# A change to a kernel

A Trainium2 kernel in raw Bass. Each change is traced through the code before it is run; then its result is given, and at the end why.

## The inputs

From the reference program:

~~~python
D_MODEL = 1024
BATCH = 1
SEQ = 1024
DEPTH = 2
DEC_BATCH = 8
DEC_SEQ = 4
PAST_LEN = 2048
PAGE_SIZE = 128
N_EVEN = (DEPTH + 1) // 2
N_ODD = DEPTH // 2
H_A = 4
DK_A = D_MODEL // 16
DV_A = D_MODEL // 8
CHUNK_RET = 128
H_B = 4
DH_B = D_MODEL // 16
DV_B = 2 * DH_B
Q_BLOCK = 128
H_C = 4
DK_C = D_MODEL // 8
DV_C = D_MODEL // 4
GATE_RANK = 16
GATE_TAU = 16.0
CHUNK_GLA = 64
D_FF = ((8 * D_MODEL // 3 + 127) // 128) * 128
CONV_W = 3
ROPE_THETA = 10000.0
EPS = 1e-6
AB_WIDTHS = (H_A * DK_A, H_A * DK_A, H_A * DV_A, H_A * DV_A, H_B * 2 * DH_B, H_B * 2 * DH_B, H_B * DV_B)
MIX_AB = H_A * DV_A + H_B * DV_B
C_WIDTHS = (H_C * DK_C, H_C * DK_C, H_C * DV_C, H_C * DV_C, GATE_RANK)
MIX_C = H_C * DV_C
kernel_name = 'hybrid_retention_diffattn_gla_convffn_step'
~~~

The reference program's inputs, by name, type and shape:

~~~text
x_prompt: float32 [1, 1024, 1024]
x_sample: float32 [8, 4, 1024]
cache_k: float32 [1, 160, 128, 4, 128]
cache_v: float32 [1, 160, 128, 4, 128]
state_ret: float32 [1, 8, 4, 64, 128]
state_gla: float32 [1, 8, 4, 128, 256]
state_conv: float32 [2, 8, 2, 5632]
page_table: int32 [8, 16]
c_prompt: float32 [1, 1024]
c_sample: float32 [8, 1024]
w_ada: float32 [2, 1024, 6144]
b_ada: float32 [2, 6144]
g_pre_mix: float32 [2, 1024]
g_post_mix: float32 [2, 1024]
g_pre_ffn: float32 [2, 1024]
g_post_ffn: float32 [2, 1024]
w_in_ab: float32 [1, 1024, 3072]
w_out_ab: float32 [1, 1024, 1024]
lam_q1: float32 [1, 64]
lam_k1: float32 [1, 64]
lam_q2: float32 [1, 64]
lam_k2: float32 [1, 64]
g_diff: float32 [1, 128]
w_in_c: float32 [1, 1024, 3088]
w_gate_c: float32 [1, 16, 512]
b_gate_c: float32 [1, 512]
g_gla: float32 [1, 256]
w_out_c: float32 [1, 1024, 1024]
w_up: float32 [2, 1024, 5632]
conv_w: float32 [2, 3, 5632]
conv_b: float32 [2, 5632]
w_down: float32 [2, 2816, 1024]
~~~

## The kernel

This version passes the check below. Parts that the changes do not touch are left out, as marked.

~~~python
from contextlib import ExitStack
import numpy as np
import concourse.bass as bass
from concourse import mybir
F32 = mybir.dt.float32
F32R = mybir.dt.float32r
I32 = mybir.dt.int32
ALU = mybir.AluOpType
ACT = mybir.ActivationFunctionType
AX = mybir.AxisListType
LN_EXP = "natural_log_exp_and_others"
P = 128
D = 1024
KB = D // P
SEQ = 1024
NB = 8
NS = 4
TS = NB * NS
T = SEQ + TS
NT = 3
TT = T // NT
PT = SEQ - 2 * TT
# ... lines 23 to 30 left out
FB = 22
# ... lines 32 to 37 left out
C9 = 1 + NB
# ... lines 39 to 57 left out
class Kit:
    def __init__(self, nc, stack, tag, spare=None):
        self.nc, self.stack, self.tag, self.spare, self.used = nc, stack, tag, spare, 0
    def sb(self, name, shape, dt=F32):
        n = int(np.prod(shape[1:]))
        if self.spare is not None and dt != F32R and self.used + n <= self.spare.shape[1]:
            view = self.spare[0:shape[0], self.used:self.used + n]
            self.used += n
            if dt != F32:
                view = view.bitcast(dt)
            names = "abcd"[:len(shape) - 1]
            return view.rearrange(f"p ({' '.join(names)}) -> p {' '.join(names)}",
                                  **dict(zip(names[1:], shape[2:]))) if len(shape) > 2 else view
        return self.stack.enter_context(self.nc.sbuf_tensor(f"{self.tag}_{name}", shape, dt))
    def ps(self, name, shape, dt=F32):
        return self.stack.enter_context(self.nc.psum_tensor(f"{self.tag}_{name}", shape, dt))
    taken = []
    def sem(self, name):
        Kit.taken.append(self.nc.alloc_semaphore(f"{self.tag}_{name}"))
        return Kit.taken[-1]
def recycle_semaphores(nc):
    nc.clear_and_free_semaphores(Kit.taken)
    Kit.taken = []
    with nc.Block():
        pass
class Seq:
    def __init__(self, eng, sem):
        self.eng, self.sem, self.n, self.base = eng, sem, 0, 0
    def link(self, ins):
        ins.then_inc(self.sem, 1)
        self.n += 1
        self.eng.wait_ge(self.sem, self.base + self.n)
        return ins
def cols(t, name, table=CONST):
    a, b = table[name]
    return t[:, a:b]
def third(ap, n):
    return ap[:, :, n * TT:(n + 1) * TT]
def bc(ap, shape):
    return ap.to_broadcast(shape)
# ... lines 98 to 100 left out
        landed = k.sem("landed")
# ... lines 102 to 137 left out
        self.nc, self.g, self.w_ada, self.first = nc, g, w_ada, first
        self.w = [k.sb(f"ada_w{i}", [P, KB, UA]) for i in range(2)]
        self.rows = k.sb("ada_rows", [P, UA])
        self.acc = k.ps("ada_acc", [P, UA])
        self.turned_rows = k.ps("ada_turned", [P, BA, P])
        self.landed = [k.sem(f"ada_landed{i}") for i in range(2)]
# ... lines 144 to 162 left out
    def take(self, act, n):
        act.wait_ge(self.multiplied, n + 1)
        act.wait_ge(self.turned, n + 1)
        self.nc.scalar.activation(self.rows[:], self.acc[:], ACT.Copy).then_inc(self.taken, 1)
# ... lines 167 to 172 left out
    def add(self, dve, n):
        dve.wait_ge(self.turned, n + 2)
        parts = self.turned_rows[:].rearrange("p j (t c) -> p j c t", t=4)[:, :, 0:C9, :]
        out = self.g.mod[:].rearrange("p l b c -> p (l b) c")[:, bass.ds((n + self.first) * BA, BA), :]
        self.nc.vector.tensor_reduce(out=out, in_=parts, axis=AX.X, op=ALU.add).then_inc(self.added, 1)
# ... lines 178 to 182 left out
        for part in parts:
# ... lines 184 to 194 left out
        c_in, zeroed, silu, dv = k.sem("c_in"), k.sem("zeroed"), k.sem("silu"), k.sem("dv")
# ... lines 196 to 229 left out
NP = 6
W = T // NP
# ... lines 232 to 234 left out
def stage_norm(nc, g, tag, spare, y, post, pre, x_in, x_out):
    with ExitStack() as stack:
        k = Kit(nc, stack, tag, spare)
        x = [k.sb(f"x{n}", [P, KB, W]) for n in range(NP)]
        NSL = 3
        sq = [k.sb(f"sq{z}", [P, KB, W]) for z in range(NSL)]
        hf = [k.sb(f"hf{z}", [P, KB, W]) for z in range(NSL)]
        root = [k.sb(f"root{z}", [P, W]) for z in range(NSL)]
        rstd = [k.sb(f"rstd{z}", [P, W]) for z in range(NSL)]
        ss = [k.ps(f"ss{z}", [P, 512]) for z in range(NSL)]
        x_landed = [k.sem(f"x_landed{n}") for n in range(NP)]
        x_stored, squared, summed, logged, rooted, dv, scaled, hid = (
            k.sem(s) for s in ("x_stored", "squared", "summed", "logged", "rooted", "dve", "scaled", "hi"))
# ... lines 248 to 259 left out
        def mod(spec, off):
            l, part = spec
            return g.mod[:, l, (part + off) * KB:(part + off + 1) * KB, :]
        def sample_mod(spec, off):
            return bc(mod(spec, off)[:, :, 1:C9].rearrange("p b (c t) -> p b c t", t=1), [P, KB, NB, NS])
        def sample_cols(t):
            return t[:, :, PW:W].rearrange("p b (c t) -> p b c t", t=NS)
        def prompt_cols(n):
            return W if n < NP - 1 else PW
        @block.vector
        def _(dve):
            chain = Seq(dve, dv)
            def add_to_x(j, n):
                ys, pc = piece(y, n), prompt_cols(n)
# ... lines 274 to 281 left out
                if n == NP - 1:
                    sy, sx = sample_cols(ys), sample_cols(x[n])
# ... lines 284 to 318 left out
        def _(act):
            nc.scalar.preload_act_table_set(LN_EXP)
            def square(j, kind, n):
                if kind == "y":
                    src = piece(y, n)
                else:
                    src = x[n][:]
                    if y is None:
                        act.wait_ge(x_landed[n], 16)
                    else:
                        act.wait_ge(dv, at[("x", n)])
                if j >= NSL:
                    act.wait_ge(summed, j - NSL + 1)
                nc.scalar.activation(sq[j % NSL][:], src, ACT.Square).then_inc(squared, 1)
            def reciprocal_root(j):
                act.wait_ge(summed, j + 1)
                if j >= NSL:
                    act.wait_ge(rooted, j - NSL + 1)
                nc.scalar.activation(root[j % NSL][:], ss[j % NSL][:, 0:W], ACT.Ln, scale=1.0 / D,
                                     bias=g.eps[:, 0:1]).then_inc(logged, 1)
                act.wait_ge(logged, j + 1)
                if j >= NSL:
                    act.wait_ge(dv, at[("rstd", j - NSL)])
                nc.scalar.activation(rstd[j % NSL][:], root[j % NSL][:], ACT.Exp, scale=-0.5).then_inc(rooted, 1)
            def scale_and_shift(n):
                pc = prompt_cols(n)
                act.wait_ge(dv, at[("h", n)])
                for b in range(KB):
                    last = nc.scalar.activation(hf[n % NSL][:, b, 0:pc], hf[n % NSL][:, b, 0:pc], ACT.Identity,
                                                scale=mod(pre, 1)[:, b, 0:1], bias=mod(pre, 0)[:, b, 0:1])
# ... lines 349 to 380 left out
def split_units(nc, pool, g, n_pairs, st, hi, lo, landed, made, freed, free_at, pool_chain):
    def split(i, u):
        pool.wait_ge(landed[u], i * 16 + 16)
        pool.wait_ge(freed, free_at(i, u))
        shape = [P, st[u].shape[1]]
# ... lines 386 to 400 left out
def stage_linear(nc, g, tag, w, sections):
    n_units = sum(s[0] for s in sections)
    with ExitStack() as stack:
        k = Kit(nc, stack, tag)
        st = [k.sb(f"st{i}", [P, UW]) for i in range(2)]
        hi = [k.sb(f"hi{i}", [P, UW], F32R) for i in range(2)]
        lo = [k.sb(f"lo{i}", [P, UW], F32R) for i in range(2)]
        acc = [k.ps(f"acc{i}", [P, NT, 512]) for i in range(2)]
        landed = [k.sem(f"landed{i}") for i in range(2)]
        made, used, taken, pc = k.sem("made"), k.sem("used"), k.sem("taken"), k.sem("pool")
# ... lines 411 to 442 left out
        def _(act):
# ... lines 444 to 446 left out
            for count, evacuate, store in sections:
                with act.Fori(at // 2, (at + count) // 2) as i:
                    for u in range(2):
                        act.wait_ge(used, i * 2 + (u + 3))
                        evacuate(i * 2 + (u - at), acc[u][:, :, 0:TT]).then_inc(taken, 1)
                        if store is not None:
                            act.wait_ge(taken, i * 2 + (u + 3))
                            dst, src = store(i * 2 + (u - at))
# ... lines 455 to 459 left out
class State:
    def __init__(self, nc, stack):
        def sb(name, shape, dt=F32):
            return stack.enter_context(nc.sbuf_tensor(name, shape, dt))
        self.const = sb("const", [P, NCONST])
        self.vec = sb("vec", [P, NVEC])
        self.ones = sb("ones", [P, P])
        self.eps = sb("eps", [P, 1])
        self.lam = sb("lam", [P, 2])
        self.mod = sb("mod", [P, 2, NMOD, C9])
# ... lines 470 to 480 left out
def stage_project(nc, g, tag, spare, w, rotated, plain, dst, w_ada=None, ada_first=0):
    (n_rot, rot_out), (n_plain, plain_out) = rotated, plain
    passes = n_rot + n_plain
    with ExitStack() as stack:
        k = Kit(nc, stack, tag, spare)
        GU = KB * GW
        st = [k.sb(f"st{i}", [P, GU]) for i in range(2)]
        hi = [k.sb(f"hi{i}", [P, GU], F32R) for i in range(2)]
        lo = [k.sb(f"lo{i}", [P, GU], F32R) for i in range(2)]
        NR = 3
        res = [k.sb(f"res{i}", [P, GW]) for i in range(NR)]
        acc = [k.ps(f"acc{i}", [P, 512]) for i in range(NR)]
        landed = [k.sem(f"landed{i}") for i in range(2)]
        stored = [k.sem(f"stored{i}") for i in range(NR)]
        made, used, summed, pc = k.sem("made"), k.sem("used"), k.sem("summed"), k.sem("pool")
        ready, turned, copied = k.sem("ready"), k.sem("turned"), k.sem("copied")
        if n_rot:
            xc = k.sb("xc", [P, GW])
            xs = k.sb("xs", [P, GW])
# ... lines 500 to 562 left out
        def _(dve):
# ... lines 564 to 566 left out
            if n_rot:
                with dve.Fori(0, n_rot) as i:
                    for q in range(DEPTH):
# ... lines 570 to 588 left out
                        nc.vector.tensor_tensor(res[q % NR][0:r], xc[0:r], xs[0:r], ALU.add).then_inc(ready, 1)
# ... lines 590 to 600 left out
        def _(act):
            split_first(nc, act, None, st, hi, lo, landed, made, pc)
            for s in range(NR):
                act.sem_inc(stored[s], 16)
            act.sem_inc(copied, 2)
            act.sem_inc(turned, NR)
            act.sem_inc(ready, NR)
            if w_ada is not None:
                ada.start_scalar(act)
            def finish(i, rotate):
# ... lines 611 to 613 left out
                for q in range(DEPTH):
# ... lines 615 to 621 left out
                    if not rotate:
                        act.wait_ge(summed, i * DEPTH + (q + 1 + DEPTH))
                        act.wait_ge(stored[q % NR], (i * (DEPTH // NR) + (q // NR + 1)) * 16)
                        nc.scalar.activation(res[q % NR][0:r], acc[q % NR][0:r, 0:GW], ACT.Copy).then_inc(ready, 1)
# ... lines 626 to 629 left out
                    if rotate:
                        act.wait_ge(turned, i * DEPTH + (q + 1 + NR))
                        nc.scalar.activation(dst[:, bass.ds(i * 4 + 2 * u, 2), t * P:t * P + r],
                                             turn[q % 2][:, :, 0:r], ACT.Copy).then_inc(copied, 1)
            if n_rot:
                with act.Fori(0, n_rot) as i:
                    finish(i, True)
            with act.Fori(n_rot, passes) as i:
# ... lines 638 to 645 stand in the diff
        st = [k.sb(f"st{i}", [P, UW]) for i in range(2)]
        hi = [k.sb(f"hi{i}", [P, UW], F32R) for i in range(NSL)]
        lo = [k.sb(f"lo{i}", [P, UW], F32R) for i in range(NSL)]
# ... lines 649 to 677 stand in the diff
            sp.dma_start(conv_out, cout[:]).then_inc(cout_out, 16)
            sp.wait_ge(cout_out, 16)
        @block.gpsimd
        def _(pool):
            def split(i, u):
                pool.wait_ge(landed[u % 2], i * 48 + 16 * (u // 2 + 1))
                pool.wait_ge(used, i * 6 + (u + 1))
                nc.gpsimd.tensor_tensor(hi[u % NSL][:], st[u % 2][:], bc(g.ones[:, 0:1], [P, UW]),
                                        ALU.mult).then_inc(pc, 1)
                pool.wait_ge(pc, i * 6 + (u + 1))
# ... lines 688 to 712 stand in the diff
                for m in range(KB):
                    if m < 2:
                        pe.wait_ge(up_taken, up_at + (m - 1))
                    else:
                        pe.wait_ge(down_taken, down_at + (m - 1))
                    for n in range(NT):
                        last = three_passes(nc, acc[m % 2][:, n, 0:TT],
                                            lambda j: hi[(s0, s1)[j]][:, m * P:(m + 1) * P],
                                            lambda j: lo[(s0, s1)[j]][:, m * P:(m + 1) * P],
                                            lambda j: ghi[j][:, n * TT:(n + 1) * TT],
                                            lambda j: glo[j][:, n * TT:(n + 1) * TT], 2)
                    if m < KB - 1:
# ... lines 725 to 744 stand in the diff
                    c = n * 2 + x
# ... lines 746 to 753 stand in the diff
                    nc.scalar.activation(samples(up[x])[:, None, :, 0:2], cin[:, bass.ds(c, 1), :, :],
                                         ACT.Copy).then_inc(up_taken, 1)
                    act.wait_ge(up_taken, c + 1)
                    nc.scalar.activation(cout[:, bass.ds(c, 1), 0:2], up[x][:, None, SEQ:HIST], ACT.Copy)
                    nc.scalar.activation(cout[:, bass.ds(c, 1), 2:].rearrange("p o (b t) -> p o b t", t=2),
                                         samples(up[x])[:, None, :, NS:], ACT.Copy)
                    if not first:
                        act.wait_ge(lod if x == 0 else prod, n)
                    wv, bv = g.conv(l, c)
                    nc.scalar.activation(cv[x][:, 2:], up[x][:, 2:], ACT.Identity, scale=wv(2), bias=bv)\
                        .then_inc(affine, 1)
                act.wait_ge(conv[0], n + 1)
                nc.scalar.activation(cv[0][:, 2:], cv[0][:, 2:], ACT.Gelu_apprx_tanh).then_inc(gelued, 1)
                act.wait_ge(prod, n + 1)
                if down_used is not None:
                    act.wait_ge(used, down_used)
# ... lines 770 to 785 stand in the diff
                wv, _ = g.conv(l, n * 2 + x)
                dve.wait_ge(affine, n * 2 + (x + 1))
                nc.vector.scalar_tensor_tensor(out=cv[x][:, 2:], in0=up[x][:, 1:UC - 1], scalar=wv(1),
                                               in1=cv[x][:, 2:], op0=ALU.mult, op1=ALU.add).then_inc(tap, 1)
                dve.wait_ge(tap, n * 2 + (x + 1))
                nc.vector.scalar_tensor_tensor(out=cv[x][:, 2:], in0=up[x][:, 0:UC - 2], scalar=wv(0),
                                               in1=cv[x][:, 2:], op0=ALU.mult, op1=ALU.add).then_inc(conv[x], 1)
# ... lines 793 to 796 left out
            def low(n, j):
# ... lines 798 to 800 left out
                nc.vector.tensor_tensor(glo[j][:, SEQ:T].rearrange("p (b t) -> p b t", t=NS),
                                        samples(cv[0])[:, :, 2:],
                                        ghi[j][:, SEQ:T].bitcast(F32).rearrange("p (b t) -> p b t", t=NS),
                                        ALU.subtract).then_inc(lod, 1)
            def add(i, m, first_used):
                if m < KB - 1:
                    dve.wait_ge(down_summed, i * 7 + (m - 6))
                else:
                    dve.wait_ge(used, first_used)
                ym = by_thirds(y[:, m:m + 1, :])
                nc.vector.tensor_tensor(ym, ym, acc[m % 2][:, :, 0:TT], ALU.add).then_inc(down_taken, 1)
            for n in range(2):
                taps(n, 0)
                taps(n, 1)
# ... lines 815 to 821 stand in the diff
                taps(i * 2, 1)
                add(i, 2, u)
                add(i, 3, u)
                gate(i * 2)
                for m in range(4, KB):
                    add(i, m, u)
                low(i * 2, 0)
                taps(i * 2 + 1, 0)
                taps(i * 2 + 1, 1)
# ... lines 831 to 837 stand in the diff
GP = NPG // PG
def load_pages(sp, ids, q, cache):
    return [sp.value_load(ids[0:1, bass.ds(q * NPG + j, 1)], min_val=0, max_val=cache.shape[0] - 1) for j in range(NPG)]
def load_page(sp, cache, page, order, dst, j):
    return sp.dma_start(dst[:, j:j + 1], cache[bass.ds(page, 1)].rearrange(order))
def stage_retention(nc, g, qkT, rot, val, o, state_in, state_out, sstate_out, pages, ids, cache_k, kt):
    with ExitStack() as stack:
# ... lines 845 to 852 left out
        S = k.sb("S", [P, 2, DV])
# ... lines 854 to 858 left out
        summed, deltaed, stated, copied = (k.sem(x) for x in ("summed", "deltaed", "stated", "copied"))
# ... lines 860 to 864 left out
        def _(sp):
# ... lines 866 to 875 left out
            sp.dma_start(state_out, S[:]).then_inc(state_stored, 16)
            sp.wait_ge(state_stored, 16)
        @block.scalar
        def _(act):
            act.sem_inc(copied, 2)
            with act.Fori(0, NCH // 2) as i:
                for z in range(2):
                    act.wait_ge(scored, i * 2 + (z + 1))
                    nc.scalar.activation(kc[z][:], qkT[:, KA:KA + 2, bass.ds(i * 2 * CH + z * CH, CH)],
                                         ACT.Copy).then_inc(kcopied, 1)
                for z in range(2):
                    act.wait_ge(summed, i * 2 + (z + 1))
                    nc.scalar.activation(o[:, 0:H, bass.ds(i * 2 * CH + z * CH, CH)], ps_o[z][:],
                                         ACT.Copy).then_inc(copied, 1)
        @block.tensor
        def _(pe):
            pe.sem_inc(scored, 2)
            pe.sem_inc(deltaed, 2)
# ... lines 894 to 918 left out
        def _(dve):
            for z in range(2):
                nc.vector.memset(qz[z][:], 0.0)
            nc.vector.memset(S[:], 0.0).then_inc(zeroed, 1)
# ... lines 923 to 948 left out
    with ExitStack() as stack:
# ... lines 950 to 958 left out
        ss = k.sb("ss", [P, NB, 2, DV])
# ... lines 960 to 962 left out
        landed, out_done, ids_in, keys_in = (k.sem(x) for x in ("landed", "out_done", "ids_in", "keys_in"))
        qready, scored, masked, summed, deltaed, stated, dv = (
# ... lines 965 to 1041 left out
def stage_attention(nc, g, qkT, cache_k, cache_v, ids, kt, val, o):
    SC = 64 ** -0.5
    STEPS = 2 * NCH
# ... lines 1045 to 1050 left out
    with ExitStack() as stack:
# ... lines 1052 to 1057 left out
        mx, nm, sums, rs = (k.sb(x, [P, 2]) for x in ("mx", "nm", "sums", "rs"))
# ... lines 1059 to 1063 left out
        mixed, turned, aready, summed, copied, dv = (
# ... lines 1065 to 1222 left out
        def _(dve):
# ... lines 1224 to 1228 left out
            LINKS = 7
            def masked_max(i, s):
                qb = s % NCH
                L = (qb + 1) * CH
                for m in range(2):
                    link = i * (LINKS * STEPS) + (LINKS * s + 2 * m)
# ... lines 1235 to 1385 left out
def stage_heads(nc, g, tag, o, gate, plan):
    NBLK = max(len(b) for b, _, _ in plan)
# ... lines 1388 to 1390 left out
        sq = [k.sb(f"sq{z}", [P, NBLK, T]) for z in range(2)]
        ln = [k.sb(f"ln{z}", [P, T]) for z in range(2)]
        rstd = [k.sb(f"rstd{z}", [P, T]) for z in range(2)]
        ss = [k.ps(f"ss{z}", [P, NT, 512]) for z in range(2)]
        gated = [k.sem(f"gated{z}") for z in range(2)]
        squared, summed, logged, rooted, mixed, hid, dv = (
            k.sem(x) for x in ("squared", "summed", "logged", "rooted", "mixed", "hid", "dv"))
# ... lines 1398 to 1475 left out
def stage_gate(nc, g, w_a, w_gate, scan_mask, b):
    RANK = 16
# ... lines 1478 to 1489 left out
        acc = z[1][0:RANK]
        landed, split, summed, taken, gated, expd, minned, subbed, scanned = (
            k.sem(x) for x in ("landed", "split", "summed", "taken", "gated", "expd", "minned", "subbed", "scanned"))
# ... lines 1493 to 1561 left out
def stage_gla(nc, g, qk, b, levels, v_dram, o, state_out, ahead):
    NL = len(LEVELS)
    IT = 1.0 / TAU
    DG = 256
    with ExitStack() as stack:
# ... lines 1567 to 1569 left out
        E = [k.sb(f"E{l}", [P, H, CH]) for l in range(NL)]
        X = [k.sb(f"X{l}", [P, H, CH]) for l in range(NL)]
# ... lines 1572 to 1576 left out
        S = k.sb("S", [P, H, DG])
# ... lines 1578 to 1585 left out
        kd_made, qe_made, turned, kd_taken, summed, deltaed, stated, copied = (
            k.sem(x) for x in ("kd_made", "qe_made", "turned", "kd_taken", "summed", "deltaed", "stated", "copied"))
# ... lines 1588 to 1621 left out
        def _(act):
# ... lines 1623 to 1629 left out
            def state_exps(c):
# ... lines 1631 to 1635 left out
                nc.scalar.activation(el[:, :, None], b[:, :, bass.ds(c * CH + (CH - 1), 1)], ACT.Exp,
                                     scale=IT).then_inc(l_exped, 1)
# ... lines 1638 to 1644 left out
            def take(c):
                act.wait_ge(turned, c + 2)
                act.wait_ge(deltaed, c + 1)
                nc.scalar.activation(kdT[:], ps_t[:], ACT.Copy).then_inc(kd_taken, 1)
                act.wait_ge(summed, c + 2)
                nc.scalar.activation(chunk(o, c), ps_o[:], ACT.Copy).then_inc(copied, 1)
# ... lines 1651 to 1727 left out
        def _(dve):
# ... lines 1729 to 1737 left out
            def scale_level(c, l):
# ... lines 1739 to 1741 left out
                xh, eh, th = halves(X[l][:], s), halves(E[l][:], s), halves(chunk(qk, c), s)
# ... lines 1743 to 1785 left out
def stage_gla_samples(nc, g, qk, b, levels, picks, v, ss, o, state_out):
    IT = 1.0 / TAU
    DG = 256
    LV = [l for l, s in enumerate(LEVELS) if 2 * s <= NS]
    with ExitStack() as stack:
# ... lines 1791 to 1795 left out
        E = [k.sb(f"E{l}", [P, H, TS]) for l in range(len(LV))]
        X = [k.sb(f"X{l}", [P, H, TS]) for l in range(len(LV))]
# ... lines 1798 to 1807 left out
        landed, dv, exped, grammed, turned, taken, summed, deltaed, done, decayed, out_done = (
            k.sem(x) for x in ("landed", "dv", "exped", "grammed", "turned", "taken", "summed", "deltaed", "done",
                               "decayed", "out_done"))
# ... lines 1811 to 1879 left out
        def _(act):
# ... lines 1881 to 1887 left out
            nc.scalar.activation(kdT[0:TS], ps_t[:], ACT.Copy).then_inc(taken, 1)
            for h in range(H):
                act.wait_ge(state_read, h + 1)
                nc.scalar.activation(read[:, h], ps_d[:, 2 * h:2 * h + 2, :], ACT.Copy).then_inc(read_taken, 1)
# ... lines 1892 to 1894 left out
        def _(pe):
            pe.wait_ge(dv, at["mult"])
# ... lines 1897 to 1910 left out
            pe.wait_ge(dv, at["select"])
# ... lines 1912 to 1921 left out
            for h in range(H):
                pe.wait_ge(dv, at[("vm", h)])
# ... lines 1924 to 1929 left out
def decoder_step(nc, a, outs):
    def scratch(name, shape):
        return nc.dram_tensor(name, shape, F32, kind="Internal").ap()
    Kit.taken = []
    x_0, x_1, x_2 = (scratch(f"x_{i}", [P, KB, T]) for i in range(3))
    v_gla = scratch("v_gla", [4, T, GW])
    gates = scratch("gates", [P, KB, T])
    with ExitStack() as life:
        g = State(nc, life)
        g.lam_in = [a[n] for n in ("lam_q1", "lam_k1", "lam_q2", "lam_k2")]
        def sb(stack, name, shape, dt=F32):
            return stack.enter_context(nc.sbuf_tensor(name, shape, dt))
        def operand(stack, tag):
            g.ahi, g.alo = (stack.enter_context(nc.sbuf_tensor(f"{tag}_{x}", [P, KB, T], F32R, side="right"))
                            for x in ("hi", "lo"))
        def copy_to(dst, scale=1.0):
            return lambda u, s: nc.scalar.activation(by_thirds(dst[:, bass.ds(u, 1), :]), s, ACT.Copy, scale=scale)
# ... lines 1947 to 1956 left out
        with ExitStack() as first:
# ... lines 1958 to 1966 left out
            kt = [sb(first, f"kt{n}", [P, GP, H, PAGE]) for n in range(PG)]
            stage_retention(nc, g, qkT, outs["rotated"], outs["values"], y, a["state_ret"],
                            outs["ret_prompt"], outs["ret_sample"], a["pages"], ids, a["cache_k"], kt)
            stage_attention(nc, g, qkT, a["cache_k"], a["cache_v"], ids, kt, outs["values"], y)
        recycle_semaphores(nc)
        h = life.enter_context(ExitStack())
# ... lines 1973 to 1981 stand in the diff
        with ExitStack() as second:
            qk = sb(second, "qk", [P, 2 * H, T])
            b = sb(second, "b", [P, H, T])
            stage_linear(nc, g, "qkr", a["w_qkr"],
                         [(H, copy_to(qk, DV ** -0.5), None), (H, copy_to(qk[:, H:2 * H, :]), None),
                          (2 * H, silu_to(y), gate_store)])
            stage_gate(nc, g, a["w_a"], a["w_gate"], a["scan"], b)
            h.close()
            states = sb(second, "sample_states", [P, NB, H, 256])
            v_samples = sb(second, "v_samples", [TS, H, 256])
            stage_gla(nc, g, qk, b, a["levels"], v_gla, y, outs["gla_prompt"],
                      [(states[:], a["state_gla"]), (v_samples[:], v_gla[:, SEQ:T, :].rearrange("h p e -> p h e"))])
            stage_gla_samples(nc, g, qk, b, a["levels"], a["picks"], v_samples, states, y, outs["gla_sample"])
        operand(life, "m")
# ... lines 1996 to 2004 stand in the diff
    def put(name, a):
        a = np.asarray(a, np.float64).astype(np.float32)
        c[:a.shape[0], CONST[name][0]:CONST[name][1]] = a.reshape(a.shape[0], -1)
    i = np.arange(P)
    put("ident", np.eye(P))
    put("causal", np.where(i[None, :] <= i[:, None], 0.0, NEG))
    gamma = 1.0 - np.exp2(-5.0 - np.arange(H))
    scale = 64 ** -0.5
# ... lines 2013 to 2016 left out
    half = (i // 64)[:, None]
# ... lines 2018 to 2040 left out
    first = np.where(t < SEQ, t % CH == 0, (t - SEQ) % NS == 0)
# ... lines 2042 to 2060 left out
def _ffn_units(w_up, w_down):
    up = _units(w_up).reshape(2, FB, P, UW)
    down = w_down.reshape(FB, P, D)
# ... lines 2064 to 2109 left out
OUTPUTS = {"rotated": [6, T, GW], "values": [4, T, GW], "ret_prompt": [P, 2, DV], "ret_sample": [P, NB, 2, DV],
           "x_out": [P, KB, T], "gla_prompt": [P, H, 256], "gla_sample": [P, NB, H, 256],
           "conv0": [P, 2 * FB, 2 * C9], "conv1": [P, 2 * FB, 2 * C9]}
def kernel(**inputs):
# ... lines 2114 to 2119 left out
    outs = {n: nc.dram_tensor(n, s, F32, kind="ExternalOutput").ap() for n, s in OUTPUTS.items()}
# ... lines 2121 to 2137 left out
~~~

## The check

Each version is built for the chip and then run in the instruction-level simulator with its race detector on. The run must end, and the outputs must be finite and agree with the reference within bounds. A version can fail by a data race, a semaphore race, a deadlock, NaN or inf, wrong values, a read of memory that it has not written, or a refusal by the build. The simulator fills memory that was never written with NaN and refuses most reads of bytes that still belong to an earlier tile.

## Change 1, to the kernel above

~~~diff
--- before.py
+++ after.py
@@ -638,8 +638,12 @@
                 finish(i, False)
             for s in range(NR):
                 act.wait_ge(stored[s], (passes * (DEPTH // NR) + 1) * 16)
-def stage_ffn(nc, g, tag, l, w, y, conv_in, conv_out):
+def stage_out_ffn(nc, g, tag, l, w_out, w, y, post, pre, x_in, x_out, conv_in, conv_out):
     PAIRS = FB // 2
+    OUT = 2 * KB
+    T01 = 2 * TT
+    HB = KB // 2
+    POST, PRE = (0, 1, 4), (2, 3, 5)
     with ExitStack() as stack:
         k = Kit(nc, stack, tag)
         NSL = 3
@@ -649,29 +653,63 @@
         HIST = SEQ + 2
         UC = HIST + NB * (NS + 2)
         up = [k.sb(f"up{i}", [P, UC]) for i in range(2)]
+        cin = k.sb("cin", [P, 2 * FB, NB, 2])
+        cout = k.sb("cout", [P, 2 * FB, 2 * C9])
+        sqs = k.sb("sqs", [P, T01])
+        sqt = k.sb("sqt", [P, TT])
+        sq = [k.sb(f"sq{z}", [P, T01]) for z in range(2)]
+        root = [k.sb(f"root{z}", [P, TT]) for z in range(2)]
+        rstd = [k.sb(f"rstd{z}", [P, TT]) for z in range(2)]
+        with ExitStack() as early:
+            xs = [Kit(nc, early, tag).sb(f"xs{z}", [P, KB, TT]) for z in range(2)]
         cv = [k.sb(f"cv{i}", [P, UC]) for i in range(2)]
         ghi = [k.sb(f"ghi{j}", [P, T], F32R) for j in range(2)]
         glo = [k.sb(f"glo{j}", [P, T], F32R) for j in range(2)]
-        cin = k.sb("cin", [P, 2 * FB, NB, 2])
-        cout = k.sb("cout", [P, 2 * FB, 2 * C9])
         acc = [k.ps(f"acc{i}", [P, NT, 512]) for i in range(2)]
+        ss = [k.ps(f"ss{z}", [P, 512]) for z in range(2)]
         landed = [k.sem(f"landed{i}") for i in range(2)]
         made, used, pc = k.sem("made"), k.sem("used"), k.sem("pool")
         up_taken, down_taken, down_summed = k.sem("up_taken"), k.sem("down_taken"), k.sem("down_summed")
         cin_in, cout_out, affine, gelued, hid = (k.sem(x) for x in ("cin", "cout", "affine", "gelu", "hi"))
         conv = [k.sem(f"conv{i}") for i in range(2)]
         tap, prod, lod, zeroed = k.sem("tap"), k.sem("prod"), k.sem("lo"), k.sem("zeroed")
+        sq_made, sq_added = k.sem("sq_made"), k.sem("sq_added")
+        x_landed = [k.sem(f"x_landed{n}") for n in range(NT)]
+        x_stored, summed, logged, rooted = k.sem("x_stored"), k.sem("summed"), k.sem("logged"), k.sem("rooted")
+        x_made, x_squared, t_made, hi_made, lo_made = (
+            k.sem(x) for x in ("x_made", "x_squared", "t_made", "hi_made", "lo_made"))
+        first_done, first_taken, dv = k.sem("first_done"), k.sem("first_taken"), k.sem("dve")
         block = stack.enter_context(nc.Block())
+        def S(u):
+            return (OUT + u) % NSL
         def samples(t):
             return t[:, HIST:UC].rearrange("p (b c) -> p b c", c=NS + 2)
+        def mod(spec, off):
+            lm, part = spec
+            return g.mod[:, lm, (part + off) * KB:(part + off + 1) * KB, :]
+        def sample_mod(spec, off, h):
+            return bc(mod(spec, off)[:, h * HB:(h + 1) * HB, 1:C9].rearrange("p b (c t) -> p b c t", t=1),
+                      [P, HB, NB, NS])
+        def prompt_cols(n):
+            return PT if n == NT - 1 else TT
+        def half(t, h):
+            return t[:, h * HB:(h + 1) * HB, :]
+        def tail_cols(t):
+            return t[:, :, PT:TT].rearrange("p b (c t) -> p b c t", t=NS)
         @block.sync
         def _(sp):
             for u in range(2):
-                sp.dma_start(st[u][:], w[u]).then_inc(landed[u], 16)
-            sp.dma_start(cin[:], conv_in).then_inc(cin_in, 16)
-            with sp.Fori(1, PAIRS * 3) as i:
+                sp.dma_start(st[u][:], w_out[u]).then_inc(landed[u], 16)
+            for u in range(2, OUT):
+                sp.wait_ge(made, u - 1)
+                sp.dma_start(st[u % 2][:], w_out[u % KB]).then_inc(landed[u % 2], 16)
+                if u == 4:
+                    for n in range(2):
+                        sp.dma_start(xs[n][:], x_in[:, :, n * TT:(n + 1) * TT]).then_inc(x_landed[n], 16)
+                    sp.dma_start(cin[:], conv_in).then_inc(cin_in, 16)
+            with sp.Fori(0, PAIRS * 3) as i:
                 for u in range(2):
-                    sp.wait_ge(made, i * 2 + (u - 1))
+                    sp.wait_ge(made, i * 2 + (OUT + u - 1))
                     sp.dma_start(st[u][:], w[i * 2 + u]).then_inc(landed[u], 16)
             sp.wait_ge(up_taken, 2 * FB)
             sp.wait_ge(affine, 2 * FB)
@@ -688,25 +726,75 @@
                 nc.gpsimd.tensor_tensor(lo[u % NSL][:], st[u % 2][:], hi[u % NSL][:].bitcast(F32),
                                         ALU.subtract).then_inc(made, 1)
             pool.wait_ge(made, 1)
-            for u in range(1, 6):
+            for u in range(1, OUT):
                 split(0, u)
-            with pool.Fori(1, PAIRS) as i:
-                for u in range(6):
+            with pool.Fori(0, PAIRS) as i:
+                for u in range(OUT, OUT + 6):
                     split(i, u)
         @block.tensor
         def _(pe):
             pe.sem_inc(used, NSL)
-            def up_unit(s, a, made_at, wait_sem, wait_at):
-                pe.wait_ge(made, made_at)
-                if wait_sem is not None:
-                    pe.wait_ge(wait_sem, wait_at)
-                for n in range(NT):
+            def thirds(s, a, ns):
+                for n in ns:
                     last = three_passes(nc, acc[a][:, n, 0:TT],
                                         lambda kk: hi[s][:, kk * P:(kk + 1) * P],
                                         lambda kk: lo[s][:, kk * P:(kk + 1) * P],
                                         lambda kk: third(g.ahi, n)[:, kk, :],
                                         lambda kk: third(g.alo, n)[:, kk, :], KB)
-                last.then_inc(used, 1)
+                return last
+            def up_unit(s, a, made_at, wait_sem, wait_at):
+                pe.wait_ge(made, made_at)
+                pe.wait_ge(wait_sem, wait_at)
+                thirds(s, a, range(NT)).then_inc(used, 1)
+            def post_sum(j, src):
+                nc.tensor.matmul(ss[j % 2][:, 0:TT], g.ones[:], src, start=True, stop=True).then_inc(summed, 1)
+            def pre_sum(j, n):
+                pe.wait_ge(logged, j - 1)
+                for b in range(KB):
+                    if b % HB == 0:
+                        pe.wait_ge(x_squared, 2 * n + b // HB + 1)
+                    last = nc.tensor.matmul(ss[j % 2][:, 0:TT], g.ones[:], xs[n % 2][:, b, :],
+                                            start=(b == 0), stop=(b == KB - 1))
+                last.then_inc(summed, 1)
+            for m in range(KB):
+                pe.wait_ge(made, m + 1)
+                if m >= 2:
+                    pe.wait_ge(sq_made, m - 1)
+                thirds(m % NSL, m % 2, (0, 1)).then_inc(used, 1)
+            for m in range(KB):
+                pe.wait_ge(made, KB + m + 1)
+                if m >= 2:
+                    pe.wait_ge(sq_made, KB + m - 1)
+                thirds((KB + m) % NSL, m % 2, (2,)).then_inc(used, 1)
+                if m == 0:
+                    pe.wait_ge(sq_added, KB - 1)
+                    post_sum(0, sqs[:, 0:TT])
+                    post_sum(1, sqs[:, TT:T01])
+                if m == 3:
+                    pre_sum(PRE[0], 0)
+                if m == 4:
+                    pre_sum(PRE[1], 1)
+            pe.wait_ge(made, OUT + 1)
+            pe.wait_ge(lo_made, 2)
+            thirds(S(0), 0, (0,))
+            pe.wait_ge(sq_added, 2 * KB - 2)
+            pe.wait_ge(logged, POST[2] - 1)
+            post_sum(POST[2], sqt[:])
+            pe.wait_ge(lo_made, 4)
+            thirds(S(0), 0, (1,)).then_inc(first_done, 1)
+            pe.wait_ge(made, OUT + 2)
+            thirds(S(1), 1, (0, 1))
+            pre_sum(PRE[2], 2)
+            pe.wait_ge(made, OUT + 3)
+            pe.wait_ge(first_taken, 1)
+            thirds(S(2), 0, (0, 1))
+            pe.wait_ge(lo_made, 2 * NT)
+            pe.wait_ge(sq_made, OUT)
+            thirds(S(0), 0, (2,)).then_inc(used, 1)
+            thirds(S(1), 1, (2,)).then_inc(used, 1)
+            pe.wait_ge(up_taken, 1)
+            thirds(S(2), 0, (2,)).then_inc(used, 1)
+            up_unit(S(0), 1, OUT + 4, up_taken, 2)
             def down(i, s0, s1, made_at, up_at, down_at):
                 pe.wait_ge(made, made_at)
                 pe.wait_ge(lod, i * 2)
@@ -725,20 +813,81 @@
                         last.then_inc(down_summed, 1)
                     else:
                         last.then_inc(used, 2)
-            up_unit(0, 0, 1, None, 0)
-            up_unit(1, 1, 2, None, 0)
-            up_unit(2, 0, 3, up_taken, 1)
-            up_unit(0, 1, 4, up_taken, 2)
             with pe.Fori(1, PAIRS) as i:
-                up_unit(1, 0, i * 6 - 1, up_taken, i * 4 - 1)
-                up_unit(2, 1, i * 6, up_taken, i * 4)
-                down(i, 0, 1, i * 6 + 2, i * 4 + 2, i * 8 - 8)
-                up_unit(2, 0, i * 6 + 3, down_taken, i * 8 - 1)
-                up_unit(0, 1, i * 6 + 4, down_taken, i * 8)
-            down(PAIRS, 1, 2, PAIRS * 6, PAIRS * 4, PAIRS * 8 - 8)
+                up_unit(S(1), 0, i * 6 + (OUT - 1), up_taken, i * 4 - 1)
+                up_unit(S(2), 1, i * 6 + OUT, up_taken, i * 4)
+                down(i, S(0), S(1), i * 6 + (OUT + 2), i * 4 + 2, i * 8 - 8)
+                up_unit(S(2), 0, i * 6 + (OUT + 3), down_taken, i * 8 - 1)
+                up_unit(S(0), 1, i * 6 + (OUT + 4), down_taken, i * 8)
+            down(PAIRS, S(1), S(2), PAIRS * 6 + OUT, PAIRS * 4, PAIRS * 8 - 8)
         @block.scalar
         def _(act):
+            nc.scalar.preload_act_table_set(LN_EXP)
             split_first(nc, act, None, st, hi, lo, landed, made, pc)
+            def take(m, cols, sums, added_at):
+                act.wait_ge(used, m + (NSL + 1))
+                src = acc[m % 2][:, cols, 0:TT]
+                dst = y[:, m % KB, cols.start * TT:cols.stop * TT].rearrange("p (n t) -> p n t", t=TT)
+                nc.scalar.activation(dst, src, ACT.Copy)
+                if added_at > 0:
+                    act.wait_ge(sq_added, added_at)
+                to = sums if m % KB == 0 else sq[m % 2][:, 0:(cols.stop - cols.start) * TT]
+                nc.scalar.activation(to.rearrange("p (n t) -> p n t", t=TT), src, ACT.Square).then_inc(sq_made, 1)
+            def take_third(m):
+                take(KB + m, slice(2, 3), sqt[:], (0, 7, 6)[m] if m < 3 else m + 5)
+            def reciprocal_root(j, free, free_at):
+                act.wait_ge(summed, j + 1)
+                if j >= 2:
+                    act.wait_ge(rooted, j - 1)
+                nc.scalar.activation(root[j % 2][:], ss[j % 2][:, 0:TT], ACT.Ln, scale=1.0 / D,
+                                     bias=g.eps[:, 0:1]).then_inc(logged, 1)
+                act.wait_ge(logged, j + 1)
+                if free is not None:
+                    act.wait_ge(free, free_at)
+                nc.scalar.activation(rstd[j % 2][:], root[j % 2][:], ACT.Exp, scale=-0.5).then_inc(rooted, 1)
+            def square(n):
+                for h in range(2):
+                    act.wait_ge(x_made, 2 * n + h + 1)
+                    nc.scalar.activation(half(xs[n % 2], h), half(third(y, n), h), ACT.Square).then_inc(x_squared, 1)
+                act.dma_start(x_out[:, :, n * TT:(n + 1) * TT], third(y, n)).then_inc(x_stored, 16)
+            def shift(n):
+                pc_ = prompt_cols(n)
+                for h in range(2):
+                    act.wait_ge(t_made, 2 * n + h + 1)
+                    for b in range(h * HB, (h + 1) * HB):
+                        last = nc.scalar.activation(third(g.ahi, n)[:, b, 0:pc_], xs[n % 2][:, b, 0:pc_], ACT.Identity,
+                                                    bias=mod(pre, 0)[:, b, 0:1])
+                    if pc_ < TT:
+                        last = nc.scalar.activation(half(third(g.ahi, n), h)[:, :, pc_:], half(xs[n % 2], h)[:, :, pc_:],
+                                                    ACT.Copy)
+                    last.then_inc(hi_made, 1)
+            for m in range(KB):
+                take(m, slice(0, 2), sqs[:], m - 2)
+            take_third(0)
+            reciprocal_root(POST[0], None, 0)
+            reciprocal_root(POST[1], None, 0)
+            take_third(1)
+            square(0)
+            take_third(2)
+            take_third(3)
+            reciprocal_root(PRE[0], x_made, 2)
+            square(1)
+            take_third(4)
+            shift(0)
+            reciprocal_root(PRE[1], x_made, 4)
+            take_third(5)
+            shift(1)
+            act.wait_ge(lo_made, 2)
+            act.dma_start(xs[0][:], x_in[:, :, 2 * TT:T]).then_inc(x_landed[2], 16)
+            take_third(6)
+            take_third(7)
+            reciprocal_root(POST[2], t_made, 2)
+            square(2)
+            act.wait_ge(first_done, 1)
+            nc.scalar.activation(up[0][:, 2:2 + T01].rearrange("p (n t) -> p n t", n=2), acc[0][:, 0:2, 0:TT],
+                                 ACT.Copy).then_inc(first_taken, 1)
+            reciprocal_root(PRE[2], t_made, 4)
+            shift(2)
             act.wait_ge(cin_in, 16)
             def hidden(n, j, first, used_a, used_b, down_used):
                 for x in range(2):
@@ -746,8 +895,9 @@
                     act.wait_ge(used, (used_a, used_b)[x])
                     if not first:
                         act.wait_ge(conv[x], n)
-                    nc.scalar.activation(up[x][:, 2:2 + 2 * TT].rearrange("p (n t) -> p n t", n=2),
-                                         acc[x][:, 0:2, 0:TT], ACT.Copy)
+                    if not first or x:
+                        nc.scalar.activation(up[x][:, 2:2 + 2 * TT].rearrange("p (n t) -> p n t", n=2),
+                                             acc[x][:, 0:2, 0:TT], ACT.Copy)
                     nc.scalar.activation(up[x][:, 2 + 2 * TT:HIST], acc[x][:, 2, 0:PT], ACT.Copy)
                     nc.scalar.activation(samples(up[x])[:, :, 2:], acc[x][:, 2, PT:TT].rearrange(
                         "p (b t) -> p b t", t=NS), ACT.Copy)
@@ -770,16 +920,90 @@
                 nc.scalar.activation(ghi[j][:, 0:SEQ], cv[0][:, 2:HIST], ACT.Copy)
                 nc.scalar.activation(ghi[j][:, SEQ:T].rearrange("p (b t) -> p b t", t=NS),
                                      samples(cv[0])[:, :, 2:], ACT.Copy).then_inc(hid, 1)
-            hidden(0, 0, True, 1 + NSL, 2 + NSL, None)
-            hidden(1, 1, False, 3 + NSL, 4 + NSL, None)
+            U = OUT + NSL
+            hidden(0, 0, True, U + 1, U + 2, None)
+            hidden(1, 1, False, U + 3, U + 4, None)
             with act.Fori(1, PAIRS) as i:
-                hidden(i * 2, 0, False, i * 6 + (NSL - 1), i * 6 + NSL, i * 6 + (NSL + 2))
-                hidden(i * 2 + 1, 1, False, i * 6 + (NSL + 3), i * 6 + (NSL + 4), None)
+                hidden(i * 2, 0, False, i * 6 + (U - 1), i * 6 + U, i * 6 + (U + 2))
+                hidden(i * 2 + 1, 1, False, i * 6 + (U + 3), i * 6 + (U + 4), None)
         @block.vector
         def _(dve):
             split_first(nc, None, dve, st, hi, lo, landed, made, pc)
             for x in range(2):
                 nc.vector.memset(up[x][:, 0:2], 0.0)
+            chain = Seq(dve, dv)
+            def add_squares(m, sums):
+                n = m - 1 - m // KB
+                dve.wait_ge(sq_made, m + 1)
+                dve.wait_ge(sq_added, n)
+                w_ = sums.shape[1]
+                nc.vector.tensor_tensor(sums, sums, sq[m % 2][:, 0:w_], ALU.add).then_inc(sq_added, 1)
+            def residual(n):
+                pc_, ys = prompt_cols(n), third(y, n)
+                j = POST[n]
+                dve.wait_ge(rooted, j + 1)
+                for h in range(2):
+                    yh = half(ys, h)
+                    for b in range(h * HB, (h + 1) * HB):
+                        last = nc.vector.scalar_tensor_tensor(
+                            out=ys[:, b, 0:pc_], in0=ys[:, b, 0:pc_], scalar=mod(post, 0)[:, b, 0:1],
+                            in1=rstd[j % 2][:, 0:pc_], op0=ALU.mult, op1=ALU.mult)
+                    if pc_ < TT:
+                        sy = tail_cols(yh)
+                        chain.link(nc.vector.tensor_tensor(yh[:, :, pc_:], yh[:, :, pc_:],
+                                                           bc(rstd[j % 2][:, None, pc_:], [P, HB, TS]), ALU.mult))
+                        last = nc.vector.tensor_tensor(sy, sy, sample_mod(post, 0, h), ALU.mult)
+                    chain.link(last)
+                    dve.wait_ge(x_landed[n], 16)
+                    nc.vector.tensor_tensor(yh, yh, half(xs[n % 2], h), ALU.add).then_inc(x_made, 1)
+            def normalise(n):
+                pc_, ys, t = prompt_cols(n), third(y, n), xs[n % 2]
+                j = PRE[n]
+                dve.wait_ge(rooted, j + 1)
+                for h in range(2):
+                    for b in range(h * HB, (h + 1) * HB):
+                        last = nc.vector.scalar_tensor_tensor(
+                            out=t[:, b, 0:pc_], in0=ys[:, b, 0:pc_], scalar=mod(pre, 1)[:, b, 0:1],
+                            in1=rstd[j % 2][:, 0:pc_], op0=ALU.mult, op1=ALU.mult)
+                    if pc_ < TT:
+                        th = half(t, h)
+                        st_ = tail_cols(th)
+                        chain.link(nc.vector.tensor_tensor(th[:, :, pc_:], half(ys, h)[:, :, pc_:],
+                                                           bc(rstd[j % 2][:, None, pc_:], [P, HB, TS]), ALU.mult))
+                        chain.link(nc.vector.tensor_tensor(st_, st_, sample_mod(pre, 1, h), ALU.mult))
+                        last = nc.vector.tensor_tensor(st_, st_, sample_mod(pre, 0, h), ALU.add)
+                    last.then_inc(t_made, 1)
+            def low_part(n):
+                pc_, t = prompt_cols(n), xs[n % 2]
+                for h in range(2):
+                    dve.wait_ge(hi_made, 2 * n + h + 1)
+                    for b in range(h * HB, (h + 1) * HB):
+                        last = nc.vector.scalar_tensor_tensor(
+                            out=third(g.alo, n)[:, b, 0:pc_], in0=t[:, b, 0:pc_], scalar=mod(pre, 0)[:, b, 0:1],
+                            in1=third(g.ahi, n)[:, b, 0:pc_].bitcast(F32), op0=ALU.add, op1=ALU.subtract)
+                    if pc_ < TT:
+                        last = nc.vector.tensor_tensor(half(third(g.alo, n), h)[:, :, pc_:], half(t, h)[:, :, pc_:],
+                                                       half(third(g.ahi, n), h)[:, :, pc_:].bitcast(F32), ALU.subtract)
+                    last.then_inc(lo_made, 1)
+            for m in range(1, KB):
+                add_squares(m, sqs[:])
+            residual(0)
+            add_squares(KB + 1, sqt[:])
+            residual(1)
+            add_squares(KB + 2, sqt[:])
+            add_squares(KB + 3, sqt[:])
+            normalise(0)
+            low_part(0)
+            add_squares(KB + 4, sqt[:])
+            normalise(1)
+            add_squares(KB + 5, sqt[:])
+            low_part(1)
+            add_squares(KB + 6, sqt[:])
+            add_squares(KB + 7, sqt[:])
+            residual(2)
+            normalise(2)
+            low_part(2)
+            dve.wait_ge(x_stored, 16 * NT)
             nc.vector.memset(y[:], 0.0).then_inc(zeroed, 1)
             dve.wait_ge(zeroed, 1)
             def taps(n, x):
@@ -815,7 +1039,7 @@
                 gate(n)
                 low(n, n)
             with dve.Fori(1, PAIRS) as i:
-                u = i * 6 + (NSL + 2)
+                u = i * 6 + (OUT + NSL + 2)
                 add(i, 0, u)
                 taps(i * 2, 0)
                 add(i, 1, u)
@@ -831,7 +1055,7 @@
                 gate(i * 2 + 1)
                 low(i * 2 + 1, 1)
             for m in range(KB):
-                add(PAIRS, m, PAIRS * 6 + NSL)
+                add(PAIRS, m, PAIRS * 6 + (OUT + NSL))
 QA, QB, KA, KBK = 0, 2, 6, 8
 KA_GROUP, VA_GROUP, VB_GROUP = 3, 0, 2
 PG = 4
@@ -1973,9 +2197,8 @@
         operand(h, "h")
         stage_heads(nc, g, "hd0", y, gates,
                     [([h], h, None) for h in range(H)] + [([H + h], None, [g.vcol("g_diff")]) for h in range(H)])
-        stage_linear(nc, g, "oab", a["w_out_ab"], [(KB, copy_to(y), None)])
-        stage_norm(nc, g, "n1", None, y, (0, 2), (0, 3), a["x"], x_0)
-        stage_ffn(nc, g, "f0", 0, a["w_ffn0"], y, a["conv_in0"], outs["conv0"])
+        stage_out_ffn(nc, g, "f0", 0, a["w_out_ab"], a["w_ffn0"], y, (0, 2), (0, 3), a["x"], x_0,
+                      a["conv_in0"], outs["conv0"])
         stage_norm(nc, g, "n2", None, y, (0, 5), (1, 0), x_0, x_1)
         recycle_semaphores(nc)
         stage_project(nc, g, "vc", y_flat[:], a["w_vc"], (0, None), (2, v_gla), None)
@@ -1996,9 +2219,8 @@
         g_gla = g.vcol("g_gla")
         stage_heads(nc, g, "hd1", y, gates,
                     [([2 * h, 2 * h + 1], 2 * h, [g_gla[:, 0:1], g_gla[:, 1:2]]) for h in range(H)])
-        stage_linear(nc, g, "oc", a["w_out_c"], [(KB, copy_to(y), None)])
-        stage_norm(nc, g, "n3", None, y, (1, 2), (1, 3), x_1, x_2)
-        stage_ffn(nc, g, "f1", 1, a["w_ffn1"], y, a["conv_in1"], outs["conv1"])
+        stage_out_ffn(nc, g, "f1", 1, a["w_out_c"], a["w_ffn1"], y, (1, 2), (1, 3), x_1, x_2,
+                      a["conv_in1"], outs["conv1"])
         stage_norm(nc, g, "n4", None, y, (1, 5), None, x_2, outs["x_out"])
 def _constants():
     c = np.zeros((P, NCONST), np.float32)
~~~

### Trace

1. Hunks, in order.
- Header: `stage_out_ffn` fuses out-projection, norm and FFN; `OUT = 16`, `T01 = 704`, `HB = 4`, with `TT = 352`, `PT = 320`.
- Buffers: new `sqs`, `sqt`, `sq`, `root`, `rstd`; `xs` is freed by `early` before `cv`, `ghi`, `glo` are allocated; PSUM `ss[0..1]`; 16 new semaphores.
- sync: 16 `w_out` units, `xs[0..1]`, `cin`; FFN units offset by 16.
- pool: splits 1..15, then the loop from 16.
- PE: out units, `post_sum`, `pre_sum`, first four up units interleaved.
- scalar: `take`, `reciprocal_root`, `square`, `shift`, two DMAs; `hidden` offsets.
- vector: `add_squares`, `residual`, `normalise`, `low_part`; `add` offsets.
- Driver: four stage calls removed, two replaced.

2. PSUM: `acc` takes 2 × 3 banks and `ss` 2 × 1. The total is 8, and the Trainium skill, page "PSUM — Partial Sum Buffer", gives 8 banks per partition. It fits exactly. The SBUF total cannot be formed, since `UW` and `NCONST` are left out.

3. Unit counters. Unit 2: sync waits `made >= 1`; unit 15 waits 14; loop i=0, u=0 waits 15 before unit 16 refills `st[0]`, last held by unit 14, whose split makes 15. Pool, i=0, u=16: `landed[0] >= 144`, the ninth even load; `used >= 17`, that is 14 units past the initial 3, so unit 13 has left slot 1 = `S(0)`. The last trip i=10, u=21 waits `landed[1] >= 656`: 8 + 33 odd loads = 41 × 16. Counts agree.

4. Can deferred `used` block the pool? Unit 17 needs `used >= 18` and unit 18 needs 19; both arrive by the end of the out loop (3 + 16 = 19). Unit 19 needs 20, from `thirds(S(0), 0, (2,))`, issued before `up_unit(S(0), 1, OUT + 4, ...)`. No cycle there.

5. `acc` reuse. First loop m=2 waits `sq_made >= 1`, the Square of `take(0)`, which follows its Copy. Second loop m=0 writes third 2 only, a different bank from thirds 0 and 1; m=2 waits 9, from `take_third(0)`; m=7 waits 14, from `take_third(5)`. `thirds(S(0), 0, (0,))` follows that wait, so `take(6)` is done. `thirds(S(0), 0, (2,))` waits `sq_made >= 16`; `thirds(S(2), 0, (0, 1))` waits `first_taken`. Each bank is guarded.

6. `sq` slots. `add_squares` runs m=1..7 (counts 1..7) and m=9..15 (counts 8..14). `take(3)` writes `sq[1]` after `sq_added >= 1`, the add of m=1. `take_third(1)` waits 7 (add 7 read `sq[1]`); `take_third(2)` waits 6 (add 6 read `sq[0]`); `take_third(3)` waits 8 (add 9); `take_third(7)` waits 12 (add 13). `post_sum(4)` waits 14, the final add. All match.

7. `ss`, `root`, `rstd`. `summed` order is j=0,1 (post), 2,3 (pre), 4 (post), 5 (pre), the order of the scalar calls. `pre_sum(2)` waits `logged >= 1` before reusing `ss[0]`; `pre_sum(5)` waits 4, the Ln of j=3. `rstd[0]` for j=2 waits `x_made >= 2`, for j=4 `t_made >= 2`; `rstd[1]` for j=5 waits `t_made >= 4`. These are the last readers of each slot.

8. Does `shift(n)` overwrite `g.ahi` under the out matmuls? Thirds 0 and 1 are last read in the first loop, before `pre_sum(2)`, on which `t_made` depends. `shift(2)` depends on `post_sum(4)`, issued after m=7. The PSUM page states that matmuls complete in program order, so the overwrite is late enough.

9. `xs[0]`: loaded, read by `residual(0)`, written by `square(0)` after `x_made`, read by `pre_sum(2)`, written by `normalise(0)` after `rooted >= 3`. The reload waits `lo_made >= 2`, which follows `hi_made`, and `residual(2)` waits `x_landed[2]`. `y` is zeroed after `x_stored >= 48`, the full count of three stores. `residual(2)` reads `y` third 2 after `rooted >= 5`, later than `take_third(7)`.

10. The alias. `xs` holds 2 × 8 × 352 × 4 = 22528 bytes. `UC = 1026 + 48 = 1074`, so `cv` takes 8592 bytes and `ghi`, `glo` 4 × 4224 = 16896; together 25488. Allocated in order, `xs[0]` (11264 bytes) lies under `cv[0]`, `cv[1]` and part of `ghi[0]`.

11. Who reads `xs[0]` last, and who writes `cv[0]` first? `low_part(2)` reads `xs[0]` on the vector engine; h=0 covers bytes 0..5632, h=1 bytes 5632..11264. The first write is `activation(cv[x][:, 2:], up[x][:, 2:], ACT.Identity, ...)` in `hidden(0)`, after `act.wait_ge(used, U + 1)` = 20. That increment sits on `thirds(S(0), 0, (2,))`, which follows `pe.wait_ge(lo_made, 2 * NT)`. So every `xs` access precedes the `cv` write, and `ghi`, `glo` come later still. In the second call the bytes are written by DMA under the name `xs` before any read.

12. Reads under the new names. `cv[x][:, 2:]` is written before `taps` reads it; columns 0:2 appear in no printed read. `ghi[j]` is written over 0:SEQ and SEQ:T. The body of `gate` and part of `low` are left out. The allocator's treatment of use after `early` closes is not printed, and the Trainium skill does not say.

13. Deadlock walk. Scalar: `reciprocal_root(0)` needs `post_sum(0)`, issued after m=0 and `sq_added >= 7`. `square(0)` needs `residual(0)`, which needs `rooted >= 1`. PE m=3 needs `sq_made >= 10` from `take_third(1)`; `pre_sum(2)` needs `square(0)`. `take_third(3)` needs add 9, placed after `residual(0)`. PE m=4 needs `take_third(2)`; `pre_sum(3)` needs `square(1)`, which precedes `take_third(4)`; that waits `sq_added >= 9`, add 10 after `residual(1)`. `shift(0)` needs `normalise(0)`, after add 11 and `take_third(3)`. `take_third(5)` waits 10; `shift(1)` needs `normalise(1)` after add 12. `take_third(7)` waits add 13, before `low_part(1)`. `first_done` needs `lo_made >= 4`; `pre_sum(5)` needs `square(2)`, issued before the `first_done` wait. Every wait is met.

14. Same-engine neighbours. In `residual` the scaled `yh` is linked by `chain.link(last)` before the add. `normalise(n)` reads `ys` after `rooted`, downstream of `x_made`. `low_part` follows `hi_made`, downstream of `t_made`. The copy into `up[0][:, 2:706]` is covered by the later `act.wait_ge(up_taken, c + 1)`. The store in `square` is issued after `x_made` for both halves. `first_done` and `used` ride on separate matmuls.

15. Values. The prompt path gives hi = t + bias and lo = (t + bias) − hi; sample columns receive the bias inside `normalise`. The scale `mod(pre, 1)` and bias `mod(pre, 0)` match `scale_and_shift`. The scalar engine writes F32R `g.ahi` as it writes `ghi`. `w_out[u % KB]` assumes 8 units, as `(KB, copy_to(y), None)` used.

16. Weighing. No printed count disagrees and no wait cycle appears. Space and semaphore totals cannot be formed and remain the open risk, ahead of the alias. The riskiest new access is the `cv[0]` write over `xs[0]`, closed by `pe.wait_ge(lo_made, 2 * NT)` with `act.wait_ge(used, ...)`. The forecast is a pass.

Verdict before the run: it passes the check (chance of passing: 62 in 100).

### Result

The version passed the check. It also gave the right result on a Trainium2 chip.

## Why change 1 passed

A near version failed with a data race:

~~~text
PsumBankConflict: PSUM bank conflict (core 0): PE WRITE(f0_acc0) and the earlier Activation READ(f0_acc0) both use PSUM bank 0, partitions 0-31, and nothing orders them: the earlier instruction is Activation instruction #586 and engine PE is only synchronized with Activation instructions through #584.
Prior Instruction I-9385 : ACT Activation out=[dt.float32@f0_sqs_set:[[704, 128], [1, 704]]] in=[dt.float32@f0_acc0_set:[[1536, 128], [512, 2], [1, 352]], 0, 1, 0] func=ActivationFunctionType.Square  update:S[f0_sq_made]++1
[cut]
~~~

From that version to this one (the hunks that bear on the fault; one other is left out):

~~~diff
--- before.py
+++ after.py
@@ -674,5 +674,5 @@
         conv = [k.sem(f"conv{i}") for i in range(2)]
         tap, prod, lod, zeroed = k.sem("tap"), k.sem("prod"), k.sem("lo"), k.sem("zeroed")
-        y_taken, sq_made, sq_added = k.sem("y_taken"), k.sem("sq_made"), k.sem("sq_added")
+        sq_made, sq_added = k.sem("sq_made"), k.sem("sq_added")
         x_landed = [k.sem(f"x_landed{n}") for n in range(NT)]
         x_stored, summed, logged, rooted = k.sem("x_stored"), k.sem("summed"), k.sem("logged"), k.sem("rooted")
@@ -760,10 +760,10 @@
                 pe.wait_ge(made, m + 1)
                 if m >= 2:
-                    pe.wait_ge(y_taken, m - 1)
+                    pe.wait_ge(sq_made, m - 1)
                 thirds(m % NSL, m % 2, (0, 1)).then_inc(used, 1)
             for m in range(KB):
                 pe.wait_ge(made, KB + m + 1)
                 if m >= 2:
-                    pe.wait_ge(y_taken, KB + m - 1)
+                    pe.wait_ge(sq_made, KB + m - 1)
                 thirds((KB + m) % NSL, m % 2, (2,)).then_inc(used, 1)
                 if m == 0:
@@ -790,5 +790,5 @@
             thirds(S(2), 0, (0, 1))
             pe.wait_ge(lo_made, 2 * NT)
-            pe.wait_ge(y_taken, OUT)
+            pe.wait_ge(sq_made, OUT)
             thirds(S(0), 0, (2,)).then_inc(used, 1)
             thirds(S(1), 1, (2,)).then_inc(used, 1)
@@ -834,15 +834,16 @@
                 to = sums if m % KB == 0 else sq[m % 2][:, 0:(cols.stop - cols.start) * TT]
                 nc.scalar.activation(to.rearrange("p (n t) -> p n t", t=TT), src, ACT.Square).then_inc(sq_made, 1)
-                act.sem_inc(y_taken, 1)
             def take_third(m):
                 take(KB + m, slice(2, 3), sqt[:], (0, 7, 6)[m] if m < 3 else m + 5)
             def reciprocal_root(j, free, free_at):
                 act.wait_ge(summed, j + 1)
-                nc.scalar.activation(root[:], ss[j % 2][:, 0:TT], ACT.Ln, scale=1.0 / D,
+                if j >= 2:
+                    act.wait_ge(rooted, j - 1)
+                nc.scalar.activation(root[j % 2][:], ss[j % 2][:, 0:TT], ACT.Ln, scale=1.0 / D,
                                      bias=g.eps[:, 0:1]).then_inc(logged, 1)
                 act.wait_ge(logged, j + 1)
                 if free is not None:
                     act.wait_ge(free, free_at)
-                nc.scalar.activation(rstd[j % 2][:], root[:], ACT.Exp, scale=-0.5).then_inc(rooted, 1)
+                nc.scalar.activation(rstd[j % 2][:], root[j % 2][:], ACT.Exp, scale=-0.5).then_inc(rooted, 1)
             def square(n):
                 for h in range(2):
~~~

The out-projection reuses `acc[m % 2]` every second unit, and `take` reads that accumulator twice on the scalar engine: a Copy into `y`, then a Square into `sqs`, `sqt` or `sq`. The matmuls of unit m=2 must not write bank 0 of `acc[0]` until the Square of `take(0)` has finished. The line that holds this is `pe.wait_ge(sq_made, m - 1)`. `sq_made` is attached to the Square itself by `.then_inc(sq_made, 1)`. `pe.wait_ge(sq_made, KB + m - 1)` and `pe.wait_ge(sq_made, OUT)` do the same for third 2.

The near version waited on `y_taken`, raised by a separate `act.sem_inc(y_taken, 1)` after the Square. The rule comes from the Trainium skill, page "PSUM — Partial Sum Buffer". An increment run by the sequencer can fire once earlier instructions are dispatched, before they complete, so it belongs on the engine instruction. Two engines in one bank and quadrant at once raise a collision error.

The message agrees. The prior instruction I-9385 is the Square from `f0_acc0` into `f0_sqs`, which only `take(0)` issues. PE was synchronised only through #584, short of #586. The PE instruction is cut from the message; in the code, the next write to bank 0 of `acc[0]` after the unit that `take(0)` reads is `thirds` at m=2. The change from one `root` to two is not named in the printed message.

The trace in hindsight. The `acc` reuse check in step 5 decided it: m=2 "waits `sq_made >= 1`, the Square of `take(0)`", the pair the near version lost. It did not state that the increment must ride on the Square. One count in step 1 was false: the change adds 17 semaphores, not 16 (`sq_made`, `sq_added`, three `x_landed`, then groups of four, five and three). The verdict did not rest on it. The result settles the open doubts. The build accepted the SBUF and semaphore totals (steps 2, 16). The use of `xs` after `early` closes drew no refusal (step 12). The placement in step 10 was a guess at the allocator's order. Steps 12 and 15 rested on left-out lines: `gate`, part of `low`, and the unit count of `w_out`.

To carry over. When a change makes a matmul rewrite a PSUM accumulator that another engine reads more than once, check two things: PE must wait for the completion of the last reader, for example on a semaphore raised by the last reader or by a later compute instruction of that engine, and such an increment must be attached with `then_inc` rather than issued as a following `sem_inc` with no wait or explicit drain before it.
